# A 16-by-16 early store of the first output tile is added to the DMA stream of the scaled matmul kernel

A Trainium2 kernel in Tile, reviewed for correctness before it was run.

## The reference

~~~python
import numpy as np
def setup_inputs():
    batch, m, k, n = 16, 512, 1024, 768
    return {
        "x": np.random.randn(batch, m, k).astype(np.float32),
        "weight": np.random.randn(k, n).astype(np.float32),
        "scale": np.float32(0.1),
        "add_value": np.random.randn(batch, m, n).astype(np.float32),
    }
def reference(x: np.ndarray, weight: np.ndarray, scale: float,
              add_value: np.ndarray) -> np.ndarray:
    return (scale * np.matmul(x, weight) + add_value).astype(np.float32)
import numpy as _np_drawn
_drawn = setup_inputs
def setup_inputs():
    _np_drawn.random.seed(67363958)
    return _drawn()
~~~

## The kernel before

This version passed the check below.

~~~python
from contextlib import ExitStack
import concourse.bass as bass
import concourse.tile as tile
from concourse import mybir
from concourse._compat import with_exitstack
P = 128
BLOCKS = ((0, 24), (24, 24), (48, 16))
X_SLOTS = 16
A_SLOTS = 32
W_SLOT = 16
CUT = 512
MM_BUFS = 4
XT_TILES = 4
LANES = 8
VA_BUFS = 2
MOVE = 4
STREAM = """
    x0+4 w0+8 x4+8 a0+8 a8+8 x12+4 x16+8 a16+8 x24+8 a24+8 x32+8 o0+8 o8+8 a32+8 x40+8
    a40+8 x48+8 x56+4 o16+8 o24+8 a48+4 x60+4 a52+4 a56+8 o32+16 o48+4 o52+8 o60+4
"""
def transfers():
    for word in STREAM.split():
        s, n = word[1:].split("+")
        yield word[0], int(s), int(n)
@with_exitstack
def tile_matmul_scale_add_kernel(
    ctx: ExitStack,
    tc: tile.TileContext,
    x: bass.AP,
    weight: bass.AP,
    scale: float,
    add_value: bass.AP,
    out: bass.AP,
):
    nc = tc.nc
    bf16 = mybir.dt.bfloat16
    fp32 = mybir.dt.float32
    x_f = x.flatten_outer_dims()
    add_f = add_value.flatten_outer_dims()
    out_f = out.flatten_outer_dims()
    M, K = x_f.shape
    _, N = weight.shape
    T = M // P
    MOVES = T // MOVE
    KC = K // (2 * P)
    KJ = 2 * KC
    def blocks(flat):
        return [(s, g, flat[P * s:P * (s + g), :].rearrange("(p t) n -> p t n", t=g))
                for s, g in BLOCKS]
    x_v, add_v, out_v = blocks(x_f), blocks(add_f), blocks(out_f)
    w_v = weight.rearrange("(p r) n -> p r n", p=P)
    def rows(view, s, n):
        for first, g, block in view:
            if first <= s and s + n <= first + g:
                return block[:, s - first:s - first + n, :]
        raise ValueError((s, n))
    const = ctx.enter_context(tc.tile_pool(name="const", bufs=1))
    psum = ctx.enter_context(
        tc.tile_pool(name="psum", bufs=1, space=bass.MemoryType.PSUM))
    xs = const.tile([P, X_SLOTS, K], fp32, name="xs")
    ao = const.tile([P, A_SLOTS, N], fp32, name="ao")
    w_bf = const.tile([P, KJ, N], bf16, name="w_bf")
    RUN = K // 4
    va = [const.tile([P, MOVE, 4, RUN], bf16, name=f"va{i}") for i in range(VA_BUFS)]
    xt = const.tile([P, XT_TILES, KC, P], fp32, name="xt")
    mm = psum.tile([P, MM_BUFS, 1024], fp32, name="mm")
    stream = list(transfers())
    lanes = [tc.alloc_semaphore(f"lane{i}") for i in range(LANES)]
    landed = [(lanes[i % LANES], 16 * (i // LANES + 1)) for i in range(len(stream) - 1)]
    by_act, by_pool, pool_go, turned, casts, done, made = (
        tc.alloc_semaphore(name)
        for name in ("by_act", "by_pool", "pool_go", "turned", "casts", "done", "made"))
    TURNED = MOVE * VA_BUFS
    MADE = TURNED + MM_BUFS
    def carriers(op, s, n):
        return [mark for (o, a, k), mark in zip(stream, landed)
                if o == op and a < s + n and s < a + k]
    def slots(op, s, n):
        ring = X_SLOTS if op == "x" else A_SLOTS
        k = s % ring
        assert k + n <= ring
        return slice(k, k + n)
    def engine(eng):
        known = {}
        def need(sem, value):
            if known.get(id(sem), 0) < value:
                eng.wait_ge(sem, value)
                known[id(sem)] = value
        return need
    def transfer(eng, op, s, n):
        if op == "w":
            return eng.dma_start(ao[:, W_SLOT + s:W_SLOT + s + n, :], w_v[:, s:s + n, :])
        if op == "x":
            return eng.dma_start(xs[:, slots(op, s, n), :], rows(x_v, s, n))
        if op == "a":
            return eng.dma_start(ao[:, slots(op, s, n), :], rows(add_v, s, n))
        return eng.dma_start(rows(out_v, s, n), ao[:, slots(op, s, n), :])
    def sync_engine(eng):
        need = engine(eng)
        for (op, s, n), (sem, mark) in zip(stream, landed):
            last = s + n
            if mark > 16:
                need(sem, mark - 16)
            if op == "x" and last > X_SLOTS:
                moved = 8 * -(-(last - X_SLOTS) // MOVE)
                need(by_act, moved)
                need(by_pool, moved)
            if op == "a":
                if s < W_SLOT + KJ <= A_SLOTS and last > W_SLOT:
                    need(casts, KJ)
                if s >= A_SLOTS:
                    for old in carriers("o", s - A_SLOTS, n):
                        need(*old)
            if op == "o":
                need(made, MADE + last)
            transfer(eng, op, s, n).then_inc(sem, 16)
    def mover(eng, copy, parity, count, go=None):
        need = engine(eng)
        if go is None:
            eng.preload_act_table(mybir.ActivationFunctionType.Copy)
        for q in range(MOVES):
            for mark in carriers("x", MOVE * q, MOVE):
                need(*mark)
            if q >= VA_BUFS:
                need(turned, TURNED + MOVE * (q - VA_BUFS + 1))
            if go is not None:
                eng.sem_inc(go, 1)
            k = MOVE * q % X_SLOTS
            src = xs[:, k:k + MOVE, :].rearrange("p i (b k) -> p i b k", b=4)
            for a in (parity, parity + 2):
                for b in range(4):
                    copy(va[q % VA_BUFS][32 * b:32 * b + 32, :, a, :],
                         src[32 * a:32 * a + 32, :, b, :]).then_inc(count, 1)
    def vector_engine(eng):
        need = engine(eng)
        def cast_w(s, n):
            for mark in carriers("w", s, n):
                need(*mark)
            for h in range(s, s + n, 4):
                eng.tensor_copy(w_bf[:, h:h + 4, :], ao[:, W_SLOT + h:W_SLOT + h + 4, :]).then_inc(casts, 4)
        def turn(pair):
            move, half = divmod(pair, 2)
            need(by_act, 8 * (move + 1))
            need(by_pool, 8 * (move + 1))
            if pair > 1:
                need(done, 4 * (pair - 1))
            pairs = va[move % VA_BUFS][:, 2 * half:2 * half + 2, :, :].bitcast(fp32)
            eng.transpose(
                xt[:, 2 * half:2 * half + 2, :, :].rearrange("p i c (a m) -> p i c a m", a=4),
                pairs.rearrange("p i a (k c) -> p i c a k", c=KC),
            ).then_inc(turned, 2)
        def finish(pair):
            for mark in carriers("a", 2 * pair, 2):
                need(*mark)
            need(done, 4 * (pair + 1))
            a = ao[:, slots("a", 2 * pair, 2), :]
            q = 2 * (pair % 2)
            eng.scalar_tensor_tensor(
                a, mm[:, q:q + 2, 0:N], float(scale), a,
                op0=mybir.AluOpType.mult, op1=mybir.AluOpType.add).then_inc(made, 2)
        for op, s, n in stream:
            if op == "w":
                cast_w(s, n)
        turn(0)
        turn(1)
        for pair in range(T // 2):
            finish(pair)
            if pair + 2 < T // 2:
                turn(pair + 2)
    def matmul_again(eng, product, piece, weights, start, stop):
        return eng.add_instruction(mybir.InstMatmult(
            name=nc.get_next_instruction_name(),
            engine=eng.engine,
            ins=[eng.lower_ap(weights), eng.lower_ap(piece)],
            outs=[eng.lower_ap(product)],
            start_tensor_calc=start,
            stop_tensor_calc=stop,
            tile_size=(P, P),
            tile_position=(0, 0),
            ldweights=False,
        ))
    def tensor_engine(eng):
        eng.sem_inc(turned, TURNED)
        eng.sem_inc(made, MADE)
        eng.wait_ge(casts, KJ)
        with eng.Fori(TURNED + 2, TURNED + 2 + T, XT_TILES) as i:
            for q in range(XT_TILES):
                if q % 2 == 0:
                    eng.wait_ge(turned, i + q if q else i)
                    eng.wait_ge(made, i + q if q else i)
                for j in range(KJ):
                    x2 = xt[:, q, j // 2, :].bitcast(bf16).rearrange("p (m r) -> p r m", r=2)
                    piece = x2[:, j % 2, :]
                    flags = dict(start=(j == 0), stop=(j == KJ - 1))
                    eng.matmul(mm[:, q, 0:CUT], piece, w_bf[:, j, 0:CUT], **flags)
                    m = matmul_again(eng, mm[:, q, CUT:N], piece, w_bf[:, j, CUT:N], **flags)
                if q % 2:
                    m.then_inc(done, 4)
    with tc.tile_critical(no_gpsimd_drain=True):
        sync_engine(nc.sync)
        mover(nc.scalar, nc.scalar.copy, 0, by_act)
        mover(nc.gpsimd, nc.gpsimd.tensor_copy, 1, by_pool, pool_go)
        vector_engine(nc.vector)
        tensor_engine(nc.tensor)
    transfer(nc.sync, *stream[-1])
_INS = ['x', 'weight', 'scale', 'add_value']
_OUTS = [((16, 512, 768), 'float32')]
_NUMBERS = {'scale': 0.10000000149011612}
def kernel(**inputs):
    import numpy as _np
    import concourse.bacc as _bacc
    import concourse.tile as _tile
    from concourse import mybir as _mybir
    from concourse.bass_utils import run_bass_kernel_spmd as _run
    nc = _bacc.Bacc("TRN2", target_bir_lowering=False, num_devices=1)
    arrays, args = {}, []
    for name in _INS:
        if name in _NUMBERS:
            args.append(_NUMBERS[name])
            continue
        a = _np.ascontiguousarray(inputs[name])
        if a.dtype.kind in "iu":
            a = a.astype(_np.int64)
        arrays[f"in_{name}_dram"] = a
        args.append(nc.dram_tensor(f"in_{name}_dram", a.shape, _mybir.dt.from_np(a.dtype), kind="ExternalInput").ap())
    for i, (shape, dtype) in enumerate(_OUTS):
        dt = _mybir.dt.from_np(_np.dtype(dtype))
        args.append(nc.dram_tensor(f"out_{i}_dram", shape, dt, kind="ExternalOutput").ap())
    with _tile.TileContext(nc) as tc:
        tile_matmul_scale_add_kernel(tc, *args)
    r = _run(nc, [arrays], core_ids=[0])
    got = tuple(r.results[0][f"out_{i}_dram"] for i in range(len(_OUTS)))
    return got[0]
~~~

## The change

The change adds a new transfer kind, `e`, to the sync engine's list. Once the first pair of row tiles is finished, `e0+1` stores a 16-partition by 16-column corner of tile 0 to the output, well before the first full store `o0+8`. It sits just before `x24+8`, whose own waits already come later than the first finished pair, so the stream should not slow down. The full store of those rows waits for the early one and then writes the same values again.

~~~diff
--- before.py
+++ after.py
@@ -11,13 +11,14 @@
 CUT = 512
 MM_BUFS = 4
 XT_TILES = 4
 LANES = 8
+EARLY = 16
 VA_BUFS = 2
 MOVE = 4
 STREAM = """
-    x0+4 w0+8 x4+8 a0+8 a8+8 x12+4 x16+8 a16+8 x24+8 a24+8 x32+8 o0+8 o8+8 a32+8 x40+8
-    a40+8 x48+8 x56+4 o16+8 o24+8 a48+4 x60+4 a52+4 a56+8 o32+16 o48+4 o52+8 o60+4
+    x0+4 w0+8 x4+8 a0+8 a8+8 x12+4 x16+8 a16+8 e0+1 x24+8 a24+8 x32+8 o0+8 o8+8 a32+8
+    x40+8 a40+8 x48+8 x56+4 o16+8 o24+8 a48+4 x60+4 a52+4 a56+8 o32+16 o48+4 o52+8 o60+4
 """
 def transfers():
     for word in STREAM.split():
         s, n = word[1:].split("+")
@@ -93,8 +94,11 @@
         if op == "x":
             return eng.dma_start(xs[:, slots(op, s, n), :], rows(x_v, s, n))
         if op == "a":
             return eng.dma_start(ao[:, slots(op, s, n), :], rows(add_v, s, n))
+        if op == "e":
+            return eng.dma_start(rows(out_v, s, n)[0:EARLY, :, 0:EARLY],
+                                 ao[0:EARLY, slots(op, s, n), 0:EARLY])
         return eng.dma_start(rows(out_v, s, n), ao[:, slots(op, s, n), :])
     def sync_engine(eng):
         need = engine(eng)
         for (op, s, n), (sem, mark) in zip(stream, landed):
@@ -111,8 +115,11 @@
                 if s >= A_SLOTS:
                     for old in carriers("o", s - A_SLOTS, n):
                         need(*old)
             if op == "o":
+                for early in carriers("e", s, n):
+                    need(*early)
+            if op in "oe":
                 need(made, MADE + last)
             transfer(eng, op, s, n).then_inc(sem, 16)
     def mover(eng, copy, parity, count, go=None):
         need = engine(eng)
~~~

## The check

The check is the build for the chip, then a run in the instruction-level simulator with its race detector on. The run must end, and the outputs must be finite and agree with the reference within bounds. The ways it can end:

A. it passes
B. a data race: two accesses to the same memory (SBUF, PSUM or DRAM) that nothing orders
C. a semaphore race: a wait that different increments can meet, or an increment or clear that is not ordered with a wait and can change what the wait sees
D. deadlock or hang: instructions wait on each other for ever, whether the build finds the cycle, the simulator stops, or the run times out
E. NaN or inf turns up in an output or on the way
F. wrong values: finite, but they differ from the reference by more than the check allows
G. a read of memory that was never written or still holds another tile's data, or an access out of bounds
H. the build refuses the kernel: no space, an operand or instruction that the hardware rules do not allow, or a check of the builder such as low-precision accumulation
I. the chip stops the program with an error

## The review, before the run

**Does the new wait deadlock the sync queue?** This is the first risk, because `e0+1` blocks everything behind it.
- Its wait is `need(made, MADE + last)` with `last = 1` and `MADE = 8 + 4 = 12`, so `made >= 13`.
- The tensor engine puts in 12 and `finish(0)` adds 2, so the first finish takes it from 12 to 14.
- `finish(0)` needs `a0+8` and `done >= 4`. That needs tiles 0 and 1 multiplied, hence `casts >= 8` from `w0+8` and `turned >= 10` from `turn(0)`.
- The vector engine also runs `turn(1)` first. Both turns need only move 0, which reads `x0+4`.
- All these loads stand before `e0+1` in `STREAM`. `a16+8` waits on `casts` and `x16+8` waits on moves 0 and 1, and neither depends on later transfers.

No cycle exists. `x24+8` already needed 32 copies from each mover. Move 3 waits for `turned >= 16`, which lies behind `finish(1)`, so the early wait adds no new ordering constraint there.

**Wait value 13.** It is odd while the steps are 2, so it is crossed rather than hit. Only `finish(0)` can cross it. The finishes run in order on one engine, and the tensor engine's 12 precedes them through `done`. The old code already crosses a value this way: the tensor engine waits for `made >= 10` against one step of 12. This is the place that deserves the least trust, since it depends on how the detector treats a crossed value.

**SBUF `ao` slot 0.**
- `finish(0)` writes it and `e` reads `ao[0:16, 0:1, 0:16]` after the completion increment on `made`.
- `o0+8` only reads it.
- The next writer is `a32+8`, which waits for `o0+8` through `carriers("o", 0, 8)`. By then sync has also waited for `e`.
- `finish(1)` writes slots 2 and 3, which `e` does not touch.
- The bytes that `e` reads are always written.

**DRAM output.** `e` and `o0+8` overlap on partitions 0 to 15, tile 0, columns 0 to 15. The DMA page of the Trainium skill says that sharing a queue orders no writes; only the full completion count does. The code has that wait: `for early in carriers("e", s, n): need(*early)` gives lane 0 at 32 before `o0+8` is issued. No other `o` overlaps tile 0. Both stores carry the same final values.

**Lane renumbering.** The stream now has 29 entries, of which 28 get a mark.
- `e0+1` is index 8, on lane 0 with mark 32. It first waits for lane 0 at 16, which is `x0+4` complete.
- `x24+8` moves to lane 1 at 32, `o0+8` to lane 4 at 32, `a32+8` to lane 6 at 32 and `a40+8` to lane 0 at 48.
- Each entry waits for `mark - 16`, so a lane has one DMA in flight and no count can be filled by two.
- `carriers` derives every consumer's wait from the same `landed` list, so movers and vector follow the shift.
- `o60+4` is still the last entry and still runs outside the critical section.

**Ring reuse.** `carriers("o", s - A_SLOTS, n)` matches only `o`, so `e` cannot be mistaken for the store that frees a slot. `slots("e", 0, 1)` takes the 32-slot ring and gives `slice(0, 1)`.

**Shapes and build rules.** Both sides are [16, 1, 16] fp32 with a unit-step last dim, plain HWDGE with no cast. Partitions come from dim 0. Runs of 64 bytes are slow but legal. `op in "oe"` is safe on single letters.

**Untouched parts.** PSUM slots, the transposes, the matmul flags, the weight casts and the numerics are as in the version that passed.

Chances: A 92%, B 2%, C 2%, D 1%, E 0.3%, F 0.7%, G 0.5%, H 1%, I 0.5%.

Forecast: A.

## The result

The version passed the check. It also gave the right result on a Trainium2 chip.

## An earlier try

An earlier version of this change failed with a data race:

~~~text
RaceCondition: Single-core race (core 0)
WRITE(out_0_dram) without proper synchronization with prior op WRITE(out_0_dram) that updates lane0 to 32, but this WRITE only waited on lane0 >= 16. Both are SDMA packets (numbered per (queue, engine) ring, over the whole run, in the order their producers registered them): prior is packets on HWDGE queue of SP (qSPDynamicHW) engines 0,1,2,3,4,5,6,7,8,9,10,11,12,13,14,15 (#8 on engine 0); current is packets on HWDGE queue of SP (qSPDynamicHW) engines 0,1,2,3,4,5,6,7,8,9,10,11,12,13,14,15 (#12 on engine 0): the two DMAs spray these bytes over their engines differently (or the simulator does not
Prior Instruction I-83 :  SP DMACopy wait:S[made]>=13 out=[dt.float32@out_0_dram_set:[[18432, 16], [1, 16]]] in=[dt.float32@ao_62_set:[[24576, 16], [1, 16]]] queue=qSPDynamicHW mode=Copy oob_is_err=True cce_op=AluOpType.bypass single_packet=False ant_dge_precooked=True  update:S[lane0]+=16
[cut]
~~~

From that version to this one:

~~~diff
--- before.py
+++ after.py
@@ -115,6 +115,9 @@
                 if s >= A_SLOTS:
                     for old in carriers("o", s - A_SLOTS, n):
                         need(*old)
+            if op == "o":
+                for early in carriers("e", s, n):
+                    need(*early)
             if op in "oe":
                 need(made, MADE + last)
             transfer(eng, op, s, n).then_inc(sem, 16)
~~~

## Which parts matter

Each of these was run through the same check:

- the change without its part at lines 18 to 19 (from `x0+4 w0+8 x4+8 a0+8 a8+8 x12+4 x16+8 a16+8 x24+8 a24+8 x32+8 o0+8 o8+8`) of the kernel before: passed the check
- the change without its part at lines 97 to 97 (from `return eng.dma_start(rows(out_v, s, n), ao[:, slots(op, s, n), :])`) of the kernel before: passed the check

## Why

**The two stores of the same output bytes.** `e0+1` writes partitions 0 to 15, columns 0 to 15 of tile 0, and `o0+8` writes those bytes again. They are ordered by a wait on completion in the sync engine: `for early in carriers("e", s, n):` followed by `need(*early)`. `e0+1` is entry 8 of the stream, so its mark is lane 0 at 32. The sync engine last waited for lane 0 at 16, when it issued `e0+1`, so `need` emits a real wait for 32 before `o0+8`.

The earlier try decides that this line is needed. It differed only by those lines and failed with a write-write race: the later store "only waited on lane0 >= 16". Its packets are numbered #8 and #12 on engine 0, which match stream entries 8 and 12. Without the line, the next wait for lane 0 at 32 comes from lane reuse at `a40+8`, entry 16, which is too late.

Issue order on one queue does not help. The tool says the two DMAs "spray these bytes over their engines differently", followed by an alternative that the printed text cuts off; one has 16 partitions to split, the other 128. The Trainium skill's DMA page says that only the full completion count means the data has landed. Both stores carry the same final values, so the race need not have shown as a wrong output; the detector objects to the missing order itself.

**The value that `e0+1` reads.** `if op in "oe":` makes it wait for `made >= 13`. The tensor engine adds 12, and `finish(0)` adds 2, so only `finish(0)` can pass 13, and it writes `ao` slots 0 and 1. The tool text shows this wait as `S[made]>=13`, and the final version passed with it. Leaving `e` out of that condition would let the store read slot 0 before `finish(0)` had written it. That was not run.

**Reuse of `ao` slot 0.** `a32+8` overwrites slots 0 to 7. It looks only for old `o` transfers, not for `e`. It is safe because the sync engine waits for `e0+1` before `o0+8`, and `a32+8` comes later on that engine and waits for `o0+8`. One line therefore orders both the DRAM overwrite and the SBUF reuse.

**No stall.** Before the change, `x24+8` already waited for 32 copies from each mover. Those include move 3, which waits for `turned >= 16`, reached by `turn(3)` after `finish(1)` on the vector engine. The early wait asks for less, and every load that `finish(0)` needs stands before `e0+1`.

**Lanes.** `landed` is rebuilt from the stream, and every consumer takes its mark from `carriers`. Each entry still waits for `mark - 16`, so inserting an entry leaves at most one DMA in flight per lane.

**The runs with a part left out.** Without the stream part no `e` entry exists and the rest is inert. Without the `e` branch in `transfer`, the entry falls through to the last return and stores the whole of tile 0 early. That passed too. The small shape is therefore not needed to pass the check; the same waits passed with either size.

**Not settled.** No run shows whether the detector would also have reported the slot 0 reuse in the earlier try, since the text shown reports only the output write. No run leaves `e` out of the `made` wait. Nothing shown measures time.

## On a chip

The version also gave the right result on a Trainium2 chip, so for the run shown that question is closed. Because both stores write the same values, a right result there would not by itself prove their order. That order rests on the `need(*early)` line and on the DMA skill page's account of completion counts.

## The review in hindsight

The forecast was right. The deciding step was "The code has that wait: `for early in carriers("e", s, n): need(*early)` gives lane 0 at 32 before `o0+8` is issued." The earlier try failed exactly where that wait was missing, with the same lane and the same numbers, 32 against 16. The review also refused to count the shared queue as an order, which is what the tool text bears out for this pair of stores.

The slot 0 argument was sound: "By then sync has also waited for `e`" depends on that same line, though the review did not say that the line carries both.

One doubt did not come true. The place said to deserve the least trust was the odd wait value of 13, which the check accepted. In the earlier try, which lacked the wait, the place that failed was the overlapping output write. The review closed it, but did not work out what would happen without the line: lane reuse would wait for lane 0 at 32 only at `a40+8`, after `o0+8` had been issued.

## What to carry to other kernels

When a change adds a DMA that writes bytes another DMA writes later, find the wait on the first one's full completion before the second is issued. The same queue does not supply it, and equal values do not excuse its absence to the race detector. When completion semaphores rotate over lanes, work out which value the issuing engine has already waited for at the second write, because lane reuse may bring the needed wait only later. Then check that whoever reuses the source buffer is also behind that wait.
